# A change to a kernel

A Trainium2 kernel in Tile. Each change is traced through the code before it is run; then its result is given, and at the end why.

## The inputs

From the reference program:

~~~python
D_MODEL = 1024
BATCH = 1
SEQ = 512
DEPTH = 2
CHUNK = 64
EPS = 1e-6
A_HEADS = 4
A_WIDTH = D_MODEL
A_HEAD_DIM = A_WIDTH // A_HEADS
CONV_WIDTH = 4
B_HEADS = 8
B_WIDTH = D_MODEL
B_HEAD_DIM = B_WIDTH // B_HEADS
SB_BLOCK = 128
POOL_WINDOWS = (2, 4, 8, 16)
C_GROUPS = len(POOL_WINDOWS)
C_WIDTH = 2 * D_MODEL
C_GROUP_DIM = C_WIDTH // C_GROUPS
N_EVEN = (DEPTH + 1) // 2
N_ODD = DEPTH // 2
EVEN_SPLITS = [A_WIDTH] * 5 + [A_HEADS] * 2 + [B_WIDTH] * 4
EVEN_IN = sum(EVEN_SPLITS)
EVEN_OUT = A_WIDTH + B_WIDTH
ODD_IN = 2 * C_WIDTH
DEPTH_2 = 1
HQ_A = 8
HKV_A = 2
DH_A = 64
WINDOW = 128
BLOCK_A = 128
H_B = 4
DK_B = 128
DV_B = 256
GK_RANK = 16
GATE_NORMALIZER = 16.0
CHUNK_B = 64
SUB_B = 16
D_FF = 2816
CONV_W = 3
QA_W = HQ_A * DH_A
KVA_W = HKV_A * DH_A
QKB_W = H_B * DK_B
VB_W = H_B * DV_B
SPLITS = (QA_W, KVA_W, KVA_W, QKB_W, QKB_W, VB_W, VB_W, GK_RANK, D_MODEL, D_MODEL)
IN_W = QA_W + 2 * KVA_W + 2 * QKB_W + 2 * VB_W + GK_RANK + 2 * D_MODEL
def setup_inputs(seed=0):
    out = dict(first_inputs(seed))
    for name, value in second_inputs(seed + 1).items():
        if name != "x":
            out[name + "_2"] = value
    return out
def setup_inputs(seed=0):
    import zlib
    import numpy as np
    out = dict(_drawn_inputs(seed))
    spreads = {}
    factors = {'bias_i': 200.0,
     'head_norm_g': 3.841,
     'q_norm_g_2': 8.0,
     'k_norm_g_2': 8.0,
     'sinks_2': 200.0,
     'b_gk_2': 6.998,
     'gla_norm_g_2': 6.047,
     'conv_b_2': 8.0,
     'ln_ffn_g_2': 3.463}
    for name, (base, spread) in spreads.items():
        noise = np.random.default_rng([zlib.crc32(name.encode()), seed]).standard_normal(out[name].shape)
        drawn = base * np.exp(spread * noise) if base else spread * noise
        out[name] = jnp.asarray(drawn.astype(out[name].dtype))
    for name, factor in factors.items():
        out[name] = (out[name] * factor).astype(out[name].dtype)
    return out
~~~

## The kernel

This version passes the check below. Parts that the changes do not touch are left out, as marked.

~~~python
from collections import deque
from contextlib import ExitStack
import concourse.bass as bass
import concourse.tile as tile
from concourse import mybir
from concourse.masks import make_identity
from concourse._compat import with_exitstack
F32 = mybir.dt.float32
F32R = mybir.dt.float32r
BF16 = mybir.dt.bfloat16
U8 = mybir.dt.uint8
AF = mybir.ActivationFunctionType
ALU = mybir.AluOpType
AX = mybir.AxisListType
P = 128
T = 512
NT = 4
DM = 1024
KD = 8
EPS = 1e-6
NEG = -1.0e30
SLOTW = 528
PAD = 16
WINDOWS = (2, 4, 8, 16)
LEVELS = (64, 32, 16, 8, 4, 2, 1)
DFF = 2816
NFH = 11
MANUAL = False
NSLOTS = 44
NRAW = 3
NW = 4
@with_exitstack
def kernel_body(
    ctx: ExitStack,
    tc: tile.TileContext,
    x_d, pre_norm_g, post_norm_g, w_in_ab, conv_qk, bias_i, bias_f, head_norm_g, w_out_ab, w_in_c,
    pool_w, pool_scale, w_out_c, ln_mix_g, w_in_2, q_norm_g, k_norm_g, sinks, w_gk_up,
    b_gk, gla_norm_g, w_branch_a, w_branch_b, w_out_2, ln_ffn_g, w_ffn_in, conv_w,
    conv_b, w_ffn_out,
    out_d,
    stages=6,
):
    nc = tc.nc
    if MANUAL:
        ctx.enter_context(tc.manual_schedule())
    cp = ctx.enter_context(tc.tile_pool(name="cp", bufs=1))
    sb = ctx.enter_context(tc.tile_pool(name="sb", bufs=1))
    pp = ctx.enter_context(tc.tile_pool(name="pp", bufs=1, space=bass.MemoryType.PSUM))
    uid = [0]
    def nm(s):
        uid[0] += 1
        return f"{s}_{uid[0]}"
    def slot(s="s"):
        return sb.tile([P, SLOTW], F32, tag="slot", bufs=NSLOTS, name=nm(s))
    def accb():
        return pp.tile([P, T], F32, tag="acc", bufs=4, name=nm("acc"))
    def attb():
        return pp.tile([P, T], F32, tag="att", bufs=4, name=nm("att"))
    def small(w=8):
        return sb.tile([P, 40], F32, tag="small", bufs=12, name=nm("sm"))[:, :w]
    def R(ap):
        return ap.bitcast(F32R)
    def F(ap):
        return ap.bitcast(F32)
    def v4(ap, n=4):
        return ap.rearrange("p (a b) -> p a b", a=n)
    aset = [None, None]
    SETS = {AF.Exp: "le", AF.Ln: "le", AF.Sigmoid: "sig", AF.Silu: "silu", AF.Sqrt: "sqrt"}
    def act(out, in_, func, **kw):
        r = nc.scalar.activation(out, in_, func, **kw)
        if func in SETS:
            aset[0] = SETS[func]
        aset[1] = r
        return r
    def lnexp(after=None):
        if aset[0] == "le":
            return
        aset[0] = "le"
        with tc.issue_after((after or aset[1]).ins):
            nc.scalar.preload_act_table_set("natural_log_exp_and_others")
    tt = nc.vector.tensor_tensor
    stt = nc.vector.scalar_tensor_tensor
    ts_ = nc.vector.tensor_scalar
    mm = nc.tensor.matmul
    eps_c = cp.tile([P, 1], F32, tag="eps", name="eps_c")
    nc.vector.memset(eps_c, EPS)
    nc.scalar.preload_act_table_set("sqrt_and_others")
    ident = cp.tile([P, P], F32, tag="ident", name="ident")
    make_identity(nc, ident)
    def bcast_g(row_ap, eng=None):
        g = sb.tile([P, DM], F32, tag="gb", bufs=2, name=nm("gb"))
        (eng or nc.gpsimd).dma_start(g, row_ap.partition_broadcast(P))
        return g
    xs = [cp.tile([P, DM], F32, tag=f"x{i}", name=f"x{i}") for i in range(NT)]
    def load_x(i, eng):
        eng.dma_start(xs[i], x_d[0, i * P : (i + 1) * P, :])
    load_x(0, nc.sync)
    g_pre0 = bcast_g(pre_norm_g[0], nc.scalar)
    load_x(1, nc.sync)
    load_x(2, nc.scalar)
    load_x(3, nc.sync)
    junk = cp.tile([P, T], BF16, tag="junk", name="junk")
    col_of = {}
    cols = cp.tile([P, 3 * P], F32, tag="cols", name="cols")
    C = {}
    def col(name, j=0):
        c = col_of[name] + j
        return cols[:, c : c + 1]
    def load_consts():
        C["wg_raw"] = wg_raw = slot("wg_raw")
        nc.gpsimd.memset(wg_raw[:, 0 : 8 * 64], 0.0)
        wgv = wg_raw[:, 0 : 8 * 64].rearrange("p (k c) -> p k c", k=8)
        with nc.allow_non_contiguous_dma(reason="gate columns"):
            nc.sync.dma_start(wgv[:, :, 0:4], w_in_ab[0, :, 5120:5124].rearrange("(k p) c -> p k c", p=P))
            nc.sync.dma_start(wgv[:, :, 32:36], w_in_ab[0, :, 5124:5128].rearrange("(k p) c -> p k c", p=P))
        C["gbias"] = gbias = cp.tile([64, 1], F32, tag="gbias", name="gbias")
# ... lines 117 to 129 left out
        groups, cur, used = [], [], 0
        for name, ap, n in row_specs:
            if used + n > P:
                groups.append((cur, used))
                cur, used = [], 0
            cur.append((name, ap, n, used))
            used += n
        groups.append((cur, used))
        for gi, (lst, used) in enumerate(groups):
            rt = slot("rows")
            for name, ap, n, off in lst:
                col_of[name] = gi * P + off
                if name == "qn":
                    for r_, src in ((0, q_norm_g), (1, k_norm_g)):
                        for d_ in range(2):
                            nc.sync.dma_start(rt[off + r_ : off + r_ + 1, d_ * 64 : (d_ + 1) * 64], src)
                else:
                    nc.sync.dma_start(rt[off : off + n, 0:P], ap)
            pt = attb()
            nc.tensor.transpose(pt[:, :used], rt[:used, 0:P], ident[:used, :used])
            nc.vector.tensor_copy(cols[:, gi * P : gi * P + used], pt[:, :used])
        c = col_of["qn"]
        nc.vector.tensor_scalar(cols[:, c : c + 1], cols[:, c : c + 1], 0.125, None, ALU.mult)
        C["ones_c"] = ones_c = cp.tile([P, 1], F32, tag="ones", name="ones_c")
        nc.gpsimd.memset(ones_c, 1.0)
        C["negtri"] = negtri = cp.tile([P, P], F32, tag="negtri", name="negtri")
        nc.gpsimd.memset(negtri, -1.0)
        nc.gpsimd.affine_select(negtri, negtri, pattern=[[-1, P]], compare_op=ALU.is_gt, fill=0.0, base=0, channel_multiplier=1)
        C["negones"] = negones = cp.tile([P, P], F32, tag="negones", name="negones")
        nc.gpsimd.memset(negones, -1.0)
        C["triu"] = triu = cp.tile([P, P], F32, tag="triu", name="triu")
        nc.gpsimd.memset(triu, 1.0 / 16.0)
        nc.gpsimd.affine_select(triu, triu, pattern=[[1, P]], compare_op=ALU.is_ge, fill=0.0, base=0, channel_multiplier=-1)
        C["sel4"] = sel4 = slot("sel4")[:4, :T]
        nc.gpsimd.memset(sel4, 1.0)
        nc.gpsimd.affine_select(
            sel4.rearrange("p (a b) -> p a b", a=4), sel4.rearrange("p (a b) -> p a b", a=4),
            pattern=[[-1, 4], [0, P]], compare_op=ALU.is_equal, fill=0.0, base=0, channel_multiplier=1,
        )
    items = []
    bg = deque()
    pend = []
    def add(src, kt, cw, fn, pump=1):
        items.append((src, kt, cw, fn, pump))
    def pump(n=1):
        while n > 0 and bg:
            try:
                next(bg[0])
                n -= 1
            except StopIteration:
                bg.popleft()
    state = {"dma": 0, "split": 0, "n": 0, "free": NW}
    raws, splits = {}, {}
    anchor = []
    def do_dma():
        n = state["dma"]
        if n < len(items):
            src, kt, cw, fn, _ = items[n]
            if src is None:
                raws[n] = None
                state["dma"] += 1
                return
            raw = sb.tile([P, 1024], F32, tag="raw", bufs=NRAW, name=nm("raw"))
            rv = raw[:, : kt * cw].rearrange("p (k c) -> p k c", k=kt)
            nc.sync.dma_start(rv, src)
            raws[n] = raw
        state["dma"] += 1
    def do_split():
        n = state["split"]
        if n < len(items):
            if n >= state["dma"]:
                do_dma()
            src, kt, cw, fn, _ = items[n]
            raw = raws.pop(n)
            if raw is None:
                splits[n] = (None, None)
                state["split"] += 1
                return
            w = kt * cw
            wh = sb.tile([P, 1024], F32R, tag="wh", bufs=NW, name=nm("wh"))
            wl = sb.tile([P, 1024], F32R, tag="wl", bufs=NW, name=nm("wl"))
# ... lines 211 to 238 left out
    def split_ahead(lim):
        while state["split"] < min(len(items), lim) and state["free"] > 0:
            do_split()
    def mm3(ps, ah, al, bh, bl, start, stop):
        mm(ps, ah, bh, start=start, stop=False)
        mm(ps, ah, bl, start=False, stop=False)
        mm(ps, al, bh, start=False, stop=stop)
    def fm_src(W, r0, kt, c0, cw=P):
        return W[r0 : r0 + kt * P, c0 : c0 + cw].rearrange("(k p) c -> p k c", p=P)
    def mm_fm(ps, wh, wl, c0, xk, t0=0, t1=T):
        n = len(xk)
        for k in range(n):
            xh, xl = xk[k]
            mm3(ps[:, t0:t1], wh[:, k, c0 : c0 + P], wl[:, k, c0 : c0 + P], xh[:, t0:t1], xl[:, t0:t1], k == 0, k == n - 1)
    def add_fm(W, c0, xk, evac, pump_n=1):
        def fn(wh, wl):
            ps = accb()
            mm_fm(ps, wh, wl, 0, xk())
            evac(ps)
        add(fm_src(W, 0, KD, c0), KD, P, fn, pump_n)
    def add_fm_first(W, specs, xk):
        held = []
# ... lines 261 to 278 left out
        for j, (c0, evac) in enumerate(specs):
            add(fm_src(W, 0, KD, c0), KD, P, make(j, evac), 0)
    def run_pend():
        while pend:
            pend.pop(0)()
    def add_tm256(W, c0, xk, evac, pump_n=1, use_pend=False):
        held = []
        def f0(wh, wl):
            held.append((wh, wl))
            return 0
        def f1(wh, wl):
            held.append((wh, wl))
            x = xk()
            for b in range(2):
                ps = v4(accb(), 2)
                for j in range(2):
                    i = 2 * b + j
                    if use_pend and i == 3:
                        run_pend()
                    for k in range(KD):
                        h_, l_ = held[k // 4]
                        xh, xl = x[k]
                        sl = slice(i * P, (i + 1) * P)
                        mm3(ps[:, j, :], xh[:, sl], xl[:, sl], h_[:, k % 4, :], l_[:, k % 4, :], k == 0, k == KD - 1)
                evac(b, ps)
            return 2
        add(fm_src(W, 0, 4, c0, 256), 4, 256, f0, 0 if use_pend else pump_n)
        add(fm_src(W, 512, 4, c0, 256), 4, 256, f1, pump_n)
    def add_proj_tm(W, r0, kt, xk, half_cb, tail_cb=None, pump_n=1):
        chunks = [(k, min(2, kt - k)) for k in range(0, kt, 2)]
        nlast = 2
        for half in range(2):
            st = {}
            held = []
            def make(ci, half=half, st=st, held=held):
                k0, kn = chunks[ci]
                def go(i, wh, wl, k0, kn):
                    x = xk()
                    for k in range(kn):
                        xh, xl = x[k0 + k]
                        sl = slice(i * P, (i + 1) * P)
                        mm3(st["ps"][i], xh[:, sl], xl[:, sl], wh[:, k, :], wl[:, k, :], k0 + k == 0, k0 + k == kt - 1)
                def fn(wh, wl):
                    if ci == 0:
                        st["ps"] = [None] * NT
                    if ci < len(chunks) - nlast:
                        for i in range(NT):
                            if ci == 0:
                                st["ps"][i] = accb()
                            go(i, wh, wl, k0, kn)
                        return
                    held.append((wh, wl, k0, kn))
                    if ci == len(chunks) - 1:
                        for i in range(NT):
                            for h_ in held:
                                go(i, *h_)
                            half_cb(i, half, st["ps"][i])
                            if half == 1 and tail_cb is not None:
                                run_pend()
                                pend.append(tail_cb(i))
                        return len(held)
                    return 0
                return fn
            for ci, (k0, kn) in enumerate(chunks):
                add(
                    W[r0 + k0 * P : r0 + (k0 + kn) * P, half * 512 : half * 512 + 512].rearrange("(k p) c -> p k c", p=P),
                    kn, 512, make(ci), pump_n,
                )
    hT = {}
    def new_hT():
        h_ = sb.tile([P, KD, T], F32R, tag="hTh", bufs=1, name=nm("hTh"))
        l_ = sb.tile([P, KD, T], F32R, tag="hTl", bufs=1, name=nm("hTl"))
        hT["h"], hT["l"] = h_, l_
        hT["k"] = [(h_[:, k, :], l_[:, k, :]) for k in range(KD)]
    def hk():
        return hT["k"]
    def rstd(dst, ss, n):
        act(dst, ss, AF.Sqrt, bias=eps_c, scale=1.0 / n)
        nc.vector.reciprocal(dst, dst)
    def rstd_le(dst, ss, n, w):
        v, t_ = small(w), small(w)
        ts_(v, ss, 1.0 / n, EPS, ALU.mult, ALU.add)
        lnexp()
        act(t_, v, AF.Ln)
        act(dst, t_, AF.Exp, scale=-0.5)
        tt(t_, dst, dst, ALU.mult)
        tt(t_, t_, v, ALU.mult)
        ts_(t_, t_, -0.5, 1.5, ALU.mult, ALU.add)
        tt(dst, dst, t_, ALU.mult)
    def norm_tile(i, g):
        ss = small(1)
        xn = sb.tile([P, DM], F32, tag="xn", bufs=2, name=nm("xn"))
        act(xn, xs[i], AF.Square, accum_out=ss)
        rs = small(1)
        rstd(rs, ss, DM)
        stt(xn, xs[i], rs, g, ALU.mult, ALU.mult)
        def turn():
            if i == 0:
                new_hT()
            for b in range(2):
                pt = attb()
                for k in range(4):
                    nc.tensor.transpose(pt[:, k * P : (k + 1) * P], xn[:, (4 * b + k) * P : (4 * b + k + 1) * P], ident)
                hd = hT["h"][:, 4 * b : 4 * b + 4, i * P : (i + 1) * P]
                ld = hT["l"][:, 4 * b : 4 * b + 4, i * P : (i + 1) * P]
                last = act(hd, v4(pt), AF.Copy)
                tt(ld, v4(pt), F(hd), ALU.subtract)
            return last
        return turn
    def silu_all(lst):
        sg_ = []
        for a in lst:
            s = slot("sgm")
            last = act(s[:, :T], a[:, :T], AF.Sigmoid)
            sg_.append(s)
        lnexp(last)
        for a, s in zip(lst, sg_):
            tt(a[:, :T], a[:, :T], s[:, :T], ALU.mult)
    def split_fm(src, scale=None, hi=None):
        h_, l_ = slot("yh"), slot("yl")
        hv, lv = R(h_[:, :T]), R(l_[:, :T])
        if scale is None:
            act(hv, src, AF.Copy)
            tt(lv, src, F(hv), ALU.subtract)
        else:
            act(hv, src, AF.Copy, scale=scale)
            stt(lv, src, scale, F(hv), ALU.mult, ALU.subtract)
        return hv, lv
    def post_norm_cbs(g_post, g_next):
        ssq = {}
        yg = {}
        def half_cb(i, half, ps):
            if half == 0:
                ssq[i] = small(2)
                yg[i] = []
            act(junk[:, :T], ps, AF.Square, accum_out=ssq[i][:, half : half + 1])
            y = slot("yg")
            tt(y[:, :T], ps, g_post()[:, half * T : (half + 1) * T], ALU.mult)
            yg[i].append(y)
        def tail_cb(i):
            ss = small(1)
            tt(ss, ssq[i][:, 0:1], ssq[i][:, 1:2], ALU.add)
            rs = small(1)
            rstd(rs, ss, DM)
            for half in range(2):
                sl = slice(half * T, (half + 1) * T)
                stt(xs[i][:, sl], yg[i][half][:, :T], rs, xs[i][:, sl], ALU.mult, ALU.add)
            return norm_tile(i, g_next())
        return half_cb, tail_cb
    def resid_cbs(g_next):
        def half_cb(i, half, ps):
            sl = slice(half * T, (half + 1) * T)
            tt(xs[i][:, sl], ps, xs[i][:, sl], ALU.add)
        def tail_cb(i):
            return norm_tile(i, g_next())
        return half_cb, tail_cb
    gt = {}
    def layer_even():
        W = w_in_ab[0]
# ... lines 438 to 443 left out
        def gates(wh, wl):
            wgh = sb.tile([P, 1024], F32R, tag="wh", bufs=NW, name="wgh")
            wgl = sb.tile([P, 1024], F32R, tag="wl", bufs=NW, name="wgl")
            act(wgh[:, :512], C["wg_raw"][:, :512], AF.Copy)
            tt(wgl[:, :512], C["wg_raw"][:, :512], F(wgh[:, :512]), ALU.subtract)
            gps = accb()
            for k in range(KD):
                xh, xl = hk()[k]
                mm3(gps[:64, :], wgh[:, k * 64 : (k + 1) * 64], wgl[:, k * 64 : (k + 1) * 64], xh, xl, k == 0, k == KD - 1)
            G, a_, b_ = slot("G"), slot("ga"), slot("gb_")
            Gv, av, bv = G[:64, :T], a_[:64, :T], b_[:64, :T]
            act(Gv, gps[:64, :], AF.Identity, bias=C["gbias"])
            lnexp(act(av, Gv, AF.Abs))
            act(av, av, AF.Exp, scale=-1.0)
            act(av, av, AF.Ln, bias=1.0)
            stt(av, Gv, 0.0, av, ALU.min, ALU.subtract)
            onesr = slot("onesr")
            nc.gpsimd.memset(onesr[:64, :T], 1.0)
            nc.vector.tensor_tensor_scan(bv, onesr[:64, :T], av, 0.0, ALU.mult, ALU.add)
            B4, C4 = slot("B4"), slot("C4")
            C["M4"] = M4 = slot("M4")[:4, :T]
# ... lines 465 to 478 left out
        def conv(ps, m):
            a = slot("cv")
            act(a[:, :T], ps, AF.Copy, scale=col("conv_qk", 3 * 16 + m))
            for k in range(3):
                s = 3 - k
                stt(a[:, s:T], ps[:, : T - s], col("conv_qk", k * 16 + m), a[:, s:T], ALU.mult, ALU.add)
            return a
        def mlstm_items(h):
            q, k, v, o, z = [], [], [], [], []
            def conv_to(lst, m):
                return lambda ps: lst.append(conv(ps, m))
            def to_tm(lst, func):
                def ev(b, ps):
                    s = slot("tm")
                    act(v4(s[:, :T], 2), ps, func)
                    lst.append(s)
                return ev
            def conv_last(ps):
                k.append(conv(ps, 8 + 2 * h + 1))
                silu_all(q + k)
# ... lines 499 to 525 left out
            def rest():
                hx = [slot("hx"), slot("hx")]
                ss = small(4)
                for i in range(NT):
                    ps = attb()
                    for s in range(i + 1):
                        mm(ps[:, :256], sc[s][:, (i - s) * P : (i - s + 1) * P], v[s // 2][:, (s % 2) * 256 : (s % 2) * 256 + 256],
                           start=s == 0, stop=s == i)
                    for s in range(i + 1):
                        mm(ps[:, 256:257], sc[s][:, (i - s) * P : (i - s + 1) * P], C["ones_c"], start=s == 0, stop=s == i)
                    dn = small(1)
                    act(dn, ps[:, 256:257], AF.Abs)
                    tt(dn, dn, C["gcol"][:, i, 32 + h : 33 + h], ALU.max)
                    nc.vector.reciprocal(dn, dn)
                    dst = hx[i // 2][:, (i % 2) * 256 : (i % 2) * 256 + 256]
                    stt(dst, ps[:, :256], dn, o[i // 2][:, (i % 2) * 256 : (i % 2) * 256 + 256], ALU.mult, ALU.mult)
                    act(junk[:, :256], dst, AF.Square, accum_out=ss[:, i : i + 1])
                    yield
                rs = small(4)
                rstd_le(rs, ss, 256, 4)
                for i in range(NT):
                    dst = hx[i // 2][:, (i % 2) * 256 : (i % 2) * 256 + 256]
                    stt(dst, dst, rs[:, i : i + 1], z[i // 2][:, (i % 2) * 256 : (i % 2) * 256 + 256], ALU.mult, ALU.mult)
                yield
                for j in range(2):
                    pt = attb()
                    for i in range(NT):
                        nc.tensor.transpose(
                            pt[:, i * P : (i + 1) * P], hx[i // 2][:, (i % 2) * 256 + j * P : (i % 2) * 256 + (j + 1) * P], ident
                        )
                    y[2 * h + j] = split_fm(pt, col("hn", 2 * h + j))
                    yield
            def ev_v(b, ps):
                to_tm(v, AF.Copy)(b, ps)
                if b == 0:
                    bg.append(scores())
            def ev_z(b, ps):
                to_tm(z, AF.Copy)(b, ps)
                if b == 1:
                    for s in o:
                        act(s[:, :T], s[:, :T], AF.Sigmoid)
                    silu_all(z)
                    bg.append(rest())
            add_tm256(W, 2048 + h * 256, hk, ev_v)
            add_tm256(W, 3072 + h * 256, hk, to_tm(o, AF.Copy))
            add_tm256(W, 4096 + h * 256, hk, ev_z)
        QB, KB, VB, ZB = 5128, 6152, 7176, 8200
        def stick_items(pr):
            q, k, v, z = [], [], [], []
            def cp_to(lst, func, scale=1.0):
                def ev(ps):
                    s = slot("st")
                    act(s[:, :T], ps, func, scale=scale)
                    lst.append(s)
                return ev
            def head(hh):
                A = {}
                Rs = slot("Rs")
                for s in range(NT - 1, -1, -1):
                    n = T - s * P
                    zp = attb()
                    mm(zp[:, :n], k[hh][:, s * P : (s + 1) * P], q[hh][:, s * P : T], start=True, stop=True)
                    l_ = slot("l")
                    lnexp(act(l_[:, :n], zp[:, :n], AF.Abs))
                    act(l_[:, :n], l_[:, :n], AF.Exp, scale=-1.0)
                    act(l_[:, :n], l_[:, :n], AF.Ln, bias=1.0)
                    sp = slot("sp")
                    stt(sp[:, :n], zp[:, :n], 0.0, l_[:, :n], ALU.max, ALU.add)
                    stt(l_[:, :n], zp[:, :n], 0.0, l_[:, :n], ALU.min, ALU.subtract)
                    nc.gpsimd.affine_select(
                        sp[:, :P], sp[:, :P], pattern=[[1, P]], compare_op=ALU.is_gt, fill=0.0, base=0, channel_multiplier=-1
                    )
                    yield
                    ap = attb()
                    if s < NT - 1:
                        mm(ap[:, :n], C["negtri"], sp[:, :n], start=True, stop=False)
                        mm(ap[:, P:n], C["negones"], Rs[:, (s + 1) * P : T], start=False, stop=True)
                    else:
                        mm(ap[:, :n], C["negtri"], sp[:, :n], start=True, stop=True)
                    if s > 0:
                        nc.gpsimd.tensor_copy(Rs[:, s * P : (s + 1) * P], sp[:, :P])
                        if s < NT - 1:
                            tt(Rs[:, (s + 1) * P : T], Rs[:, (s + 1) * P : T], sp[:, P:n], ALU.add)
                    tt(l_[:, :n], ap[:, :n], l_[:, :n], ALU.add)
                    act(l_[:, :n], l_[:, :n], AF.Exp)
                    nc.gpsimd.affine_select(
                        l_[:, :P], l_[:, :P], pattern=[[1, P]], compare_op=ALU.is_gt, fill=0.0, base=0, channel_multiplier=-1
                    )
                    A[s] = l_
                    yield
                o = attb()
                for s in range(NT):
                    mm(o[:, s * P : T], v[s // 2][:, (s % 2) * 256 + hh * P : (s % 2) * 256 + (hh + 1) * P], A[s][:, : T - s * P],
                       start=s == 0, stop=s == NT - 1)
                yt = slot("yt")
                tt(yt[:, :T], o, z[hh][:, :T], ALU.mult)
                y[8 + 2 * pr + hh] = split_fm(yt[:, :T])
                yield
            c0 = pr * 256
            for j in range(2):
                add_fm(W, QB + c0 + j * P, hk, cp_to(q, AF.Copy, 128.0 ** -0.5), 3)
            for j in range(2):
                add_fm(W, KB + c0 + j * P, hk, cp_to(k, AF.Copy), 3)
            def ev_v(b, ps):
                s = slot("tm")
                act(v4(s[:, :T], 2), ps, AF.Copy)
                v.append(s)
            add_tm256(W, VB + c0, hk, ev_v, 3)
            for j in range(2):
                def ev_z(ps, j=j):
                    cp_to(z, AF.Copy)(ps)
                    if j == 1:
                        silu_all(z)
                        bg.append(head(0))
                        bg.append(head(1))
                add_fm(W, ZB + c0 + j * P, hk, ev_z, 3)
        for h in range(4):
            mlstm_items(h)
        for pr in range(4):
            stick_items(pr)
        gp, gn = {}, {}
        def load_g(wh=None, wl=None):
            pass
        half_cb, tail_cb = post_norm_cbs(lambda: gt["post0"], lambda: gt["pre1"])
        first = len(items)
        add_proj_tm(w_out_ab[0], 0, 16, lambda: y, half_cb, tail_cb, 3)
        gp["first"] = first
        hook(first, lambda: (gt.__setitem__("post0", bcast_g(post_norm_g[0])), gt.__setitem__("pre1", bcast_g(pre_norm_g[1]))))
    hooks = {}
    def hook(n, f):
        src, kt, cw, fn, pm = items[n]
        def fn2(wh, wl):
            f()
            return fn(wh, wl)
        items[n] = (src, kt, cw, fn2, pm)
    def layer_odd():
        W = w_in_c[0]
        rc = {}
        mixed = [None] * 16
        def consts():
            it = cp.tile([P, PAD], F32, tag="rc_it", name="rc_it")
            nc.gpsimd.iota(it, pattern=[[1, PAD]], base=1, channel_multiplier=0, allow_small_or_imprecise_dtypes=True)
            for g, w in enumerate(WINDOWS):
                r = cp.tile([P, PAD], F32, tag=f"rc{g}", name=f"rc{g}")
                nc.vector.tensor_scalar(r, it, float(w), None, ALU.min)
                nc.vector.reciprocal(r, r)
                rc[g] = r
        pooled = {}
        zs = {}
        def ev_p(m):
            g = m // 4
            w = WINDOWS[g]
            def ev(ps):
                if not rc:
                    consts()
                p_ = slot("p")
                nc.gpsimd.memset(p_[:, :PAD], 0.0)
                act(p_[:, PAD : PAD + T], ps, AF.Copy)
                cur, d, lo = p_, 1, 1
                while d < w:
                    nx = slot("ps")
                    tt(nx[:, lo : PAD + T], cur[:, lo : PAD + T], cur[:, lo - d : PAD + T - d], ALU.add)
                    cur, d = nx, 2 * d
                    lo = lo + d
                o = slot("po")
                stt(o[:, :T], cur[:, PAD : PAD + T], 1.0 / w, p_[:, PAD : PAD + T], ALU.mult, ALU.subtract)
                t_ = small(PAD)
                tt(t_, cur[:, PAD : 2 * PAD], rc[g], ALU.mult)
                tt(o[:, :PAD], t_, p_[:, PAD : 2 * PAD], ALU.subtract)
                pooled[m] = split_fm(o[:, :T])
            return ev
        def ev_z(m):
            def ev(ps):
                s = slot("z")
                act(s[:, :T], ps, AF.Silu)
                zs[m] = s
            return ev
        def p_items(g):
            for m in range(4 * g, 4 * g + 4):
                add_fm(W, m * P, hk, ev_p(m), 0)
        def z_items(g):
            for m in range(4 * g, 4 * g + 4):
                add_fm(W, 2048 + m * P, hk, ev_z(m), 0)
        def mix_items(g):
            def make(e2):
                def fn(wh, wl):
                    xk = [pooled[4 * g + k] for k in range(4)]
                    for j in range(2):
                        m = 4 * g + 2 * e2 + j
                        ps = accb()
                        mm_fm(ps, wh, wl, j * P, xk)
                        yt = slot("yt")
                        stt(yt[:, :T], ps, col("pscale", m), zs[m][:, :T], ALU.mult, ALU.mult)
                        mixed[m] = split_fm(yt[:, :T])
                return fn
            for e2 in range(2):
                add(fm_src(pool_w[0, g], 0, 4, e2 * 256, 256), 4, 256, make(e2), 0)
        add_fm_first(W, [(m * P, ev_p(m)) for m in range(3)], hk)
        add_fm(W, 3 * P, hk, ev_p(3), 0)
        p_items(1)
        z_items(0)
        mix_items(0)
        p_items(2)
        z_items(1)
        mix_items(1)
        p_items(3)
        z_items(2)
        mix_items(2)
        z_items(3)
        mix_items(3)
        half_cb, tail_cb = post_norm_cbs(lambda: gt["post1"], lambda: gt["mix"])
        first = len(items)
        add_proj_tm(w_out_c[0], 0, 16, lambda: mixed, half_cb, tail_cb, 0)
        hook(first, lambda: (gt.__setitem__("post1", bcast_g(post_norm_g[1])), gt.__setitem__("mix", bcast_g(ln_mix_g[0]))))
    b2 = {}
    def block2_consts():
        mb = cp.tile([P, T], BF16, tag="swam", name="swam")
        mf = slot("mf")
        nc.gpsimd.memset(mf[:, :256], 0.0)
        nc.gpsimd.affine_select(mf[:, :256], mf[:, :256], pattern=[[-1, 256]], compare_op=ALU.is_ge, fill=NEG, base=P, channel_multiplier=1)
        nc.gpsimd.affine_select(mf[:, :256], mf[:, :256], pattern=[[1, 256]], compare_op=ALU.is_gt, fill=NEG, base=0, channel_multiplier=-1)
        nc.gpsimd.tensor_copy(mb[:, 0:256], mf[:, :256])
        nc.gpsimd.tensor_copy(mb[:, 256:512], mf[:, :256])
        b2["mask"] = mb
        ib = cp.tile([P, P], BF16, tag="identb", name="identb")
        nc.gpsimd.tensor_copy(ib, ident)
        b2["identb"] = ib
        sk = cp.tile([P, 8], F32, tag="sinks", name="sinks_b")
        nc.gpsimd.dma_start(sk, sinks[0].partition_broadcast(P))
        b2["sinks"] = sk
        lm = cp.tile([P, len(LEVELS), 64], U8, tag="lmask", name="lmask")
        for li, L in enumerate(LEVELS):
            f = slot("lmf")
            nc.gpsimd.memset(f[:, :64], 1.0)
            fv = f[:, :64].rearrange("p (n l) -> p n l", l=L)
            nb = 64 // L
            nc.gpsimd.affine_select(fv, fv, pattern=[[-2 * L, nb], [0, L]], compare_op=ALU.is_ge, fill=0.0, base=0, channel_multiplier=1)
            nc.gpsimd.affine_select(fv, fv, pattern=[[2 * L, nb], [0, L]], compare_op=ALU.is_ge, fill=0.0, base=L - 1, channel_multiplier=-1)
            nc.gpsimd.tensor_copy(lm[:, li, :], f[:, :64])
        b2["lm"] = lm
    def layer_two():
        W = w_in_2[0]
        QA, KA, QB, KB, VB, RB, LR, GA, GB = 0, 512, 768, 1280, 1792, 2816, 3840, 3856, 4880
# ... lines 769 to 773 left out
        def ev_qa(c):
            def ev(b, ps):
                for j in range(2):
                    i = 2 * b + j
                    if c == 0:
                        q[i] = slot("q")
                    act(q[i][:, c * 256 : (c + 1) * 256], ps[:, j, :], AF.Copy)
            return ev
        def ev_kv(b, ps):
            kv[b] = slot("kv")
            act(v4(kv[b][:, :T], 2), ps, AF.Copy)
            if b == 1:
                bg.append(swa())
# ... lines 787 to 866 left out
            def post(i, nmx, sums, ops):
                es = small(8)
                tt(es, sk8, nmx, ALU.add)
                act(es, es, AF.Exp)
                tt(es, es, sums, ALU.add)
                nc.vector.reciprocal(es, es)
                y_ = slot("ya")
                tt(v4(y_[:, :T], 8), v4(ops, 8), es.unsqueeze(2).to_broadcast([P, 8, 64]), ALU.mult)
                yt.append(y_)
# ... lines 876 to 908 left out
            def gates():
                for i in range(NT):
                    g_ = attb()
                    mm(g_, lr[:17, i * P : (i + 1) * P], up[:17, :T], start=True, stop=True)
                    a = slot("ls")
                    lnexp(act(a[:, :T], g_, AF.Abs))
                    act(a[:, :T], a[:, :T], AF.Exp, scale=-1.0)
                    act(a[:, :T], a[:, :T], AF.Ln, bias=1.0)
                    stt(a[:, :T], g_, 0.0, a[:, :T], ALU.min, ALU.subtract)
                    ls[i] = a
                    yield
            bg.append(gates())
        def gla_items(h):
            qk, v, r = [], [], []
            def ev_to(scale):
                def ev(ps):
                    s = slot("qk")
                    act(s[:, :T], ps, AF.Copy, scale=scale)
                    qk.append(s)
                return ev
            def ev_v(b, ps):
                s = slot("v")
                act(v4(s[:, :T], 2), ps, AF.Copy)
                v.append(s)
            def ev_r(b, ps):
                s = slot("r")
                act(v4(s[:, :T], 2), ps, AF.Copy)
                r.append(s)
                if b == 1:
                    silu_all(r)
                    bg.append(gla())
            def gla():
# ... lines 941 to 950 left out
                A = slot("A")
                tt(v4(A[:, :T]), v4(dp), ident.unsqueeze(1).to_broadcast([P, NT, P]), ALU.mult)
                yield
                for li, L in enumerate(LEVELS):
                    nb = T // (2 * L)
                    bv = b_[:, :T].rearrange("p (n two l) -> p n two l", two=2, l=L)
                    E = slot("E")
# ... lines 958 to 1039 left out
        add_tm256(W, QA, hk, ev_qa(0), 1, use_pend=True)
        add_tm256(W, QA + 256, hk, ev_qa(1), 1)
        add_tm256(W, KA, hk, ev_kv, 1)
        add(fm_src(W, 0, KD, LR, 16), KD, 16, lr_fn, 1)
        for h in range(4):
            gla_items(h)
        sg = {}
        def ev_g(key):
            def ev(ps):
                s = slot("sg")
                act(s[:, :T], ps, AF.Copy)
                sg[key] = s
            return ev
        for m in range(8):
            add_fm(W, GA + m * P, hk, ev_g(("a", m)), 3)
        for m in range(8):
            add_fm(W, GB + m * P, hk, ev_g(("b", m)), 3)
        mg = []
        def br_a(m2):
            def fn(wh, wl):
                pump(1000)
                if m2 == 0:
                    sg["after"] = aset[1]
                for j in range(2):
                    m = 2 * m2 + j
                    ps = accb()
                    mm_fm(ps, wh, wl, j * P, ya)
                    s = sg[("a", m)]
                    with tc.issue_after(sg["after"].ins):
                        act(s[:, :T], s[:, :T], AF.Sigmoid)
                    tt(s[:, :T], ps, s[:, :T], ALU.mult)
            return fn
        def br_b(m):
            def fn(wh, wl):
                ps = accb()
                mm_fm(ps, wh, wl, 0, yb)
                s = sg[("b", m)]
                with tc.issue_after(sg["after"].ins):
                    act(s[:, :T], s[:, :T], AF.Sigmoid)
                tt(s[:, :T], ps, s[:, :T], ALU.mult)
                tt(s[:, :T], s[:, :T], sg[("a", m)][:, :T], ALU.add)
                mg.append(split_fm(s[:, :T]))
            return fn
        for m2 in range(4):
            add(fm_src(w_branch_a[0], 0, 4, m2 * 256, 256), 4, 256, br_a(m2), 0)
            for j in range(2):
                add(fm_src(w_branch_b[0], 0, KD, (2 * m2 + j) * P), KD, P, br_b(2 * m2 + j), 0)
        half_cb, tail_cb = resid_cbs(lambda: gt["ffn"])
        first = len(items)
        add_proj_tm(w_out_2[0], 0, KD, lambda: mg, half_cb, tail_cb, 0)
        hook(first, lambda: gt.__setitem__("ffn", bcast_g(ln_ffn_g[0])))
        gs = {}
        av = {}
        def ev_a(m):
            def ev(ps):
                a = slot("a")
                act(a[:, :T], ps, AF.Identity, scale=col("cw", 2 * 22 + m), bias=col("cb", m))
                for k in range(2):
                    s = 2 - k
                    stt(a[:, s:T], ps[:, : T - s], col("cw", k * 22 + m), a[:, s:T], ALU.mult, ALU.add)
                act(a[:, :T], a[:, :T], AF.Silu)
                av[m] = a
            return ev
        def ev_u(m):
            def ev(ps):
                a = av.pop(m)
                tt(a[:, :T], ps, a[:, :T], ALU.mult)
                gs[m] = split_fm(a[:, :T])
            return ev
        for f in range(2):
# ... lines 1110 to 1113 left out
            if f == 0:
                add_fm_first(w_ffn_in[0], seq[:3], hk)
                seq = seq[3:]
            for c0, ev in seq:
                add_fm(w_ffn_in[0], c0, hk, ev, 0)
            if f == 0:
                half_cb, _ = resid_cbs(None)
                add_proj_tm(w_ffn_out[0], 0, NFH, lambda: [gs[m] for m in range(NFH)], half_cb, None, 0)
            else:
                half_cb0, _ = resid_cbs(None)
                def half_cb(i, half, ps):
                    half_cb0(i, half, ps)
                    sl = slice(half * T, (half + 1) * T)
                    nc.sync.dma_start(out_d[0, i * P : (i + 1) * P, sl], xs[i][:, sl])
                add_proj_tm(w_ffn_out[0], NFH * P, NFH, lambda: [gs[NFH + m] for m in range(NFH)], half_cb, None, 0)
    layer_even()
    if stages >= 2:
# ... lines 1131 to 1134 left out
    if stages < 3:
        for i in range(NT):
            nc.sync.dma_start(out_d[0, i * P : (i + 1) * P, :], xs[i])
_INS = ['x', 'pre_norm_g', 'post_norm_g', 'w_in_ab', 'conv_qk', 'bias_i', 'bias_f', 'head_norm_g', 'w_out_ab', 'w_in_c',
        'pool_w', 'pool_scale', 'w_out_c', 'ln_mix_g_2', 'w_in_2', 'q_norm_g_2', 'k_norm_g_2', 'sinks_2', 'w_gk_up_2',
        'b_gk_2', 'gla_norm_g_2', 'w_branch_a_2', 'w_branch_b_2', 'w_out_2', 'ln_ffn_g_2', 'w_ffn_in_2', 'conv_w_2',
        'conv_b_2', 'w_ffn_out_2']
_OUTS = [((1, 512, 1024), 'float32')]
def kernel(**inputs):
# ... lines 1144 to 1150 left out
    for name in _INS:
        a = _np.ascontiguousarray(inputs[name])
        arrays[f"in_{name}_dram"] = a
        args.append(nc.dram_tensor(f"in_{name}_dram", a.shape, _mybir.dt.from_np(a.dtype), kind="ExternalInput").ap())
    for i, (shape, dtype) in enumerate(_OUTS):
        dt = _mybir.dt.from_np(_np.dtype(dtype))
        args.append(nc.dram_tensor(f"out_{i}_dram", shape, dt, kind="ExternalOutput").ap())
# ... lines 1158 to 1163 left out
~~~

## The check

Each version is built for the chip and then run in the instruction-level simulator with its race detector on. The run must end, and the outputs must be finite and agree with the reference within bounds. A version can fail by a data race, a semaphore race, a deadlock, NaN or inf, wrong values, a read of memory that it has not written, or a refusal by the build. The simulator fills memory that was never written with NaN and refuses most reads of bytes that still belong to an earlier tile. Tile gives a tile its slot at its first write; tiles of one tag take their slots in the order in which the code first writes them, while other ready work may be reordered; a deadlock over slots is found when the kernel is built.

## Change 1, to the kernel above

~~~diff
--- before.py
+++ after.py
@@ -28,7 +28,7 @@
 MANUAL = False
 NSLOTS = 44
 NRAW = 3
-NW = 4
+NW = 3
 @with_exitstack
 def kernel_body(
     ctx: ExitStack,
@@ -157,6 +157,10 @@
         nc.gpsimd.affine_select(negtri, negtri, pattern=[[-1, P]], compare_op=ALU.is_gt, fill=0.0, base=0, channel_multiplier=1)
         C["negones"] = negones = cp.tile([P, P], F32, tag="negones", name="negones")
         nc.gpsimd.memset(negones, -1.0)
+        for n_ in ("negtri",):
+            r_ = cp.tile([P, P], F32R, tag=n_ + "_r", name=n_ + "_r")
+            nc.vector.tensor_copy(r_, C[n_])
+            C[n_ + "_r"] = r_
         C["triu"] = triu = cp.tile([P, P], F32, tag="triu", name="triu")
         nc.gpsimd.memset(triu, 1.0 / 16.0)
         nc.gpsimd.affine_select(triu, triu, pattern=[[1, P]], compare_op=ALU.is_ge, fill=0.0, base=0, channel_multiplier=-1)
@@ -394,9 +398,9 @@
         lnexp(last)
         for a, s in zip(lst, sg_):
             tt(a[:, :T], a[:, :T], s[:, :T], ALU.mult)
-    def split_fm(src, scale=None, hi=None):
+    def split_fm(src, scale=None, n=T):
         h_, l_ = slot("yh"), slot("yl")
-        hv, lv = R(h_[:, :T]), R(l_[:, :T])
+        hv, lv = R(h_[:, :n]), R(l_[:, :n])
         if scale is None:
             act(hv, src, AF.Copy)
             tt(lv, src, F(hv), ALU.subtract)
@@ -572,11 +576,13 @@
         QB, KB, VB, ZB = 5128, 6152, 7176, 8200
         def stick_items(pr):
             q, k, v, z = [], [], [], []
-            def cp_to(lst, func, scale=1.0):
+            last = {}
+            def ev_qk(lst, j, scale=None):
                 def ev(ps):
-                    s = slot("st")
-                    act(s[:, :T], ps, func, scale=scale)
-                    lst.append(s)
+                    lst.append(split_fm(ps, scale))
+                    if "qk" not in last:
+                        last["qk"] = slot("qk3")
+                    act(last["qk"][:, j * P : (j + 1) * P], ps[:, 3 * P : T], AF.Copy, scale=1.0 if scale is None else scale)
                 return ev
             def head(hh):
                 A = {}
@@ -584,7 +590,11 @@
                 for s in range(NT - 1, -1, -1):
                     n = T - s * P
                     zp = attb()
-                    mm(zp[:, :n], k[hh][:, s * P : (s + 1) * P], q[hh][:, s * P : T], start=True, stop=True)
+                    if s < NT - 1:
+                        kl, ql = slice(s * P, (s + 1) * P), slice(s * P, T)
+                        mm3(zp[:, :n], k[hh][0][:, kl], k[hh][1][:, kl], q[hh][0][:, ql], q[hh][1][:, ql], True, True)
+                    else:
+                        mm(zp[:, :n], last["qk"][:, (2 + hh) * P : (3 + hh) * P], last["qk"][:, hh * P : (hh + 1) * P], start=True, stop=True)
                     l_ = slot("l")
                     lnexp(act(l_[:, :n], zp[:, :n], AF.Abs))
                     act(l_[:, :n], l_[:, :n], AF.Exp, scale=-1.0)
@@ -595,10 +605,13 @@
                     nc.gpsimd.affine_select(
                         sp[:, :P], sp[:, :P], pattern=[[1, P]], compare_op=ALU.is_gt, fill=0.0, base=0, channel_multiplier=-1
                     )
+                    if s < NT - 1:
+                        sph, spl = split_fm(sp[:, :n], None, n)
                     yield
                     ap = attb()
                     if s < NT - 1:
-                        mm(ap[:, :n], C["negtri"], sp[:, :n], start=True, stop=False)
+                        mm(ap[:, :n], C["negtri_r"], sph, start=True, stop=False)
+                        mm(ap[:, :n], C["negtri_r"], spl, start=False, stop=False)
                         mm(ap[:, P:n], C["negones"], Rs[:, (s + 1) * P : T], start=False, stop=True)
                     else:
                         mm(ap[:, :n], C["negtri"], sp[:, :n], start=True, stop=True)
@@ -611,29 +624,33 @@
                     nc.gpsimd.affine_select(
                         l_[:, :P], l_[:, :P], pattern=[[1, P]], compare_op=ALU.is_gt, fill=0.0, base=0, channel_multiplier=-1
                     )
-                    A[s] = l_
+                    A[s] = split_fm(l_[:, :n], None, n) if s < NT - 1 else l_
                     yield
                 o = attb()
-                for s in range(NT):
-                    mm(o[:, s * P : T], v[s // 2][:, (s % 2) * 256 + hh * P : (s % 2) * 256 + (hh + 1) * P], A[s][:, : T - s * P],
-                       start=s == 0, stop=s == NT - 1)
+                for s in range(NT - 1):
+                    vs = slice((s % 2) * 256 + hh * P, (s % 2) * 256 + (hh + 1) * P)
+                    mm3(o[:, s * P : T], v[s // 2][0][:, vs], v[s // 2][1][:, vs], A[s][0], A[s][1], s == 0, False)
+                mm(o[:, 3 * P : T], last["v"][:, hh * P : (hh + 1) * P], A[NT - 1][:, :P], start=False, stop=True)
                 yt = slot("yt")
                 tt(yt[:, :T], o, z[hh][:, :T], ALU.mult)
                 y[8 + 2 * pr + hh] = split_fm(yt[:, :T])
                 yield
             c0 = pr * 256
             for j in range(2):
-                add_fm(W, QB + c0 + j * P, hk, cp_to(q, AF.Copy, 128.0 ** -0.5), 3)
+                add_fm(W, QB + c0 + j * P, hk, ev_qk(q, j, 128.0 ** -0.5), 3)
             for j in range(2):
-                add_fm(W, KB + c0 + j * P, hk, cp_to(k, AF.Copy), 3)
+                add_fm(W, KB + c0 + j * P, hk, ev_qk(k, 2 + j), 3)
             def ev_v(b, ps):
-                s = slot("tm")
-                act(v4(s[:, :T], 2), ps, AF.Copy)
-                v.append(s)
+                v.append(split_fm(ps.rearrange("p a b -> p (a b)")))
+                if b == 1:
+                    last["v"] = slot("v3")
+                    act(last["v"][:, :256], ps[:, 1, :], AF.Copy)
             add_tm256(W, VB + c0, hk, ev_v, 3)
             for j in range(2):
                 def ev_z(ps, j=j):
-                    cp_to(z, AF.Copy)(ps)
+                    s = slot("st")
+                    act(s[:, :T], ps, AF.Copy)
+                    z.append(s)
                     if j == 1:
                         silu_all(z)
                         bg.append(head(0))
~~~

### Trace

**Step 1. The hunks.**
- `NW = 3`: tags `wh` and `wl` go from four to three buffers of 4096 bytes each, and `state["free"]` starts at 3.
- `C["negtri_r"]`: a new [128,128] F32R constant of 512 bytes per partition, copied on VectorE.
- `split_fm(src, scale, n=T)`: width becomes a parameter; it still takes two tiles of tag `slot`.
- `ev_qk`: each q or k becomes a split pair; one `qk3` slot per pair of heads keeps the last 128 tokens in F32.
- `zp`: `mm3` for s = 2, 1, 0 and a plain `mm` from `qk3` for s = 3.
- `sp`: an additional split `sph, spl` for s < 3.
- `ap`: two matmuls with `negtri_r`, then the `negones` one.
- `A[s]`: a split pair for s < 3.
- `o`: `mm3` for s = 0..2, plain `mm` with `last["v"]` for s = 3.
- Projections: v becomes two split pairs plus a `v3` slot; `ev_z` is written out in place.

**Step 2. NW = 3.** Are there enough weight buffers for what is held? `add_proj_tm` has `nlast = 2`, `add_tm256` holds two, and both `add_fm_first` calls with printed arguments pass three specs. Three items held together just fit three buffers. `gates` additionally takes `wgh` and `wgl` from the same tags, with no visible charge to `state["free"]`. How many splits are ahead at that moment lies in `do_split` and `run_items`, which are partly left out. This stays open and carries no weight.

**Step 3. `negtri_r`.** Does it read finished bytes? `C["negtri"]` is set by a memset and an `affine_select` above the loop; the copy follows in code, and Tile orders that read after those writes. The name `C["negtri_r"]` is stored in `load_consts`, as `negtri` is. The VectorE copy is SBUF to SBUF, and its output tile is F32R. Space grows by 512 bytes while two buffers of 4096 go. Closed.

**Step 4. The operands.** `ev_qk` reads PSUM `ps[:, 3 * P : T]`, 128 columns, into `last["qk"]` at j = 0, 1 for q and 2, 3 for k. `head` uses `(2 + hh)` and `hh`: for hh = 1 k at 384..512 and q at 128..256, which match. In `split_fm(ps, 128.0 ** -0.5)` the scale is an immediate in both `act` and `stt`, and `stt` has one PSUM input and one SBUF input. The scale is applied to q alone, as before.

For v, `ps` is `v4(accb(), 2)`, [128,2,256]; its rearrangement to 512 columns matches `src`. At b = 1, `ps[:, 1, :]` is token tile 3, which is what s = 3 needs. No index fault here.

**Step 5. Accumulation.** In `ap`, s = 2 has n = 256: the first `mm` starts over all 256 columns, the second adds there, and `negones` adds columns 128..256. In `o`, s = 0 starts over all 512 columns; s = 1 and 2 add to 128..512 and 256..512; the final `mm` adds 384..512 and stops. The Trainium skill's page "PSUM — Partial Sum Buffer" says that a matmul without the first flag adds where the written bit is set; the first matmul covered every column. Correct.

**Step 6. Slots that stay live.** Can tag `slot`, `NSLOTS = 44`, hold the larger working set? Every entry of `y` is a `split_fm` pair. The four mlstm heads give y[0..7], 16 slots. Each stick pair adds two entries, 4 slots. All are read by `add_proj_tm(w_out_ab[0], 0, 16, lambda: y, ...)` over two halves, so none is released during the stick items.

Old counts for pair 3: 16 + 12 = 28 for y, plus q 2, k 2, v 2, z 2, a total of 36, plus two `sgm` = 38. In head 0: Rs 1, up to four l, one sp, so at most 42. The old code fits.

**Step 7. The new set, pair 0 to pair 3.** One pair now holds q 2×2 = 4, k 4, `qk3` 1, v 4, `v3` 1, z 2: 16 slots.
- Pair 0: 16 for y + 16 = 32. There is room for a head.
- Pair 1: 20 + 16 = 36. In head 0: Rs 37; s = 3 keeps l, 38; s = 2 takes l 39, sp 40, split 42, later leaves A[2] as two, 40; s = 1 takes l, sp, two split = 44, just the limit, then leaves A[1], 42. At s = 0 the `zp` `mm3` is the last reader of q[0] and k[0], which frees four. By itself the pair fits, without overlap.
- Pair 2: 24 + 16 = 40, `sgm` 42 and back to 40. Head 0: Rs 41; s = 3: l 42, sp 43, and back to 42 once sp is used, with l kept as A[3]. At s = 2: l 43, sp 44, and `split_fm(sp[:, :n], None, n)` asks for `yh`, 45, and `yl`, 46.
- Pair 3: 28 + 16 = 44 before the two `sgm` of `silu_all(z)`.

**Step 8. Could something be released for slot 45?** In pair 2 at s = 2, q[0] and k[0] are still read at s = 1 and 0; q[1], k[1] and `qk3` wait for `head(1)`, appended to `bg` behind `head(0)`; v, `v3`, z and A[3] wait for `o`; Rs is read at s = 2 by `negones` and updated later; l becomes A[2]; sp is the source of the split itself. The y entries wait for the output projection. Every release comes from an instruction after the blocked write.

Could the scheduler bring those releases forward? Tiles of one tag are first written in code order, so any later l, sp or `yh` stays behind this one. The `ap` of s = 2 needs `sph`, and later `att` tiles are behind it in their tag, so the s = 1 and s = 0 `zp` that would free q[0] and k[0] cannot pass it either. Blocked.

**Step 9. Does the unseen pumping rescue it?** Overlap between pairs, driven by `pump_n = 3`, only adds live slots of the next pair to those above; it cannot lower the y count. Should mlstm constants still live, the count rises. Even with each pair's heads fully finished first, pair 3 alone needs 44 + `sgm`: the z product needs the `sgm` tile, and q, k and v are freed only by heads that are coded after it. The excess does not depend on the left-out lines.

**Step 10. Remaining places.** `F(hv)` and the narrowed `hv` cover `[:n]` in both writing and reading; `A[s][0]` is n wide and matches `o[:, s * P : T]`. `rest`, `layer_odd` and the printed second-block calls use the default n = 512. No further fault is seen.

**Step 11. Weighing.** The numerics and operands trace correctly. The possible `gates` question on `wh` is undecided. The certain fault is the slot count: 46 tiles wanted of 44 in the third pair and again in the fourth, with every release behind the blocked write. The forecast is a deadlock over slots, found while the kernel is built.

Verdict before the run: it deadlocks (chance of passing: 4 in 100).

### Result

The version deadlocked.

~~~text
DeadlockException: Deadlock detected!
Tile gb_1312_7563 (needed by I-7564, InstDMACopy from kernel.py::92) is waiting for a slot of tag 'gb' of pool 'sb' (bufs=2); all of that tag's slots are held by gb_804_4990, gb_805_4992.
Tile sp_583_3894 (needed by I-3895, InstTensorScalarPtr from kernel.py::603) is waiting for a slot of tag 'slot' of pool 'sb' (bufs=44); all of that tag's slots are held by Rs_561_3803, l_563_3806, l_582_3890, qk3_459_3291, qk3_575_3867, st_551_3757, st_556_3790, v3_546_3724, yh_162_1176, yh_172_1293, yh_254_1905, yh_260_1920, yh_342_2532, yh_352_2649, yh_409_2985, yh_412_2994, yh_457_3287, yh_475_3366, yh_489_3415, yh_493_3446, yh_509_3515, yh_537_3612, yh_541_3667, yh_544_3720, yh_573_3863, yh_579_3882, yl_163_1177, yl_173_1294, yl_255_1906, yl_261_1921, yl_343_2533, yl_353_2650, yl_410_2986 [cut]
Tile wh_663_4302 (needed by I-4304, InstActivation from kernel.py::70) is waiting for a slot of tag 'wh' of pool 'sb' (bufs=3); all of that tag's slots are held by wh_611_4027, wh_627_4096, wh_641_4144.
Tile raw_670_4339 (needed by I-4340, InstDMACopy from kernel.py::198) is waiting for a slot of tag 'raw' of pool 'sb' (bufs=3); all of that tag's slots are held by raw_640_4142, raw_655_4192, raw_665_4306.
Tile acc_659_4247 (needed by I-4248, InstMatmult from kernel.py::247) is waiting for a slot of tag 'acc' of pool 'pp' (bufs=4); all of that tag's slots are held by acc_590_3917, acc_608_3997, acc_624_4066, acc_656_4194.
If the tiles on a line above must be live at the same time, raise bufs= for their tag or give some of them another tag.
  line 1175, in kernel: with _tile.TileContext(nc) as tc:
~~~

## Trying a fix

Steps 7 to 9 found it, though overlap brings it forward: sp_583 is head 0's s = 1 in pair 1, beside qk3_575 of pair 2. The holder list is cut. The repair needs fewer live `slot` tiles, no pair overlap, and the room freed by NW = 3.

~~~diff
--- before.py
+++ after.py
@@ -27,5 +27,5 @@
 NFH = 11
 MANUAL = False
-NSLOTS = 44
+NSLOTS = 47
 NRAW = 3
 NW = 3
@@ -399,7 +399,11 @@
         for a, s in zip(lst, sg_):
             tt(a[:, :T], a[:, :T], s[:, :T], ALU.mult)
-    def split_fm(src, scale=None, n=T):
-        h_, l_ = slot("yh"), slot("yl")
-        hv, lv = R(h_[:, :n]), R(l_[:, :n])
+    def split_fm(src, scale=None, n=T, in_xn=False):
+        if in_xn:
+            w_ = sb.tile([P, DM], F32, tag="xn", bufs=2, name=nm("yx"))
+            hv, lv = R(w_[:, :n]), R(w_[:, T : T + n])
+        else:
+            h_, l_ = slot("yh"), slot("yl")
+            hv, lv = R(h_[:, :n]), R(l_[:, :n])
         if scale is None:
             act(hv, src, AF.Copy)
@@ -558,5 +562,5 @@
                             pt[:, i * P : (i + 1) * P], hx[i // 2][:, (i % 2) * 256 + j * P : (i % 2) * 256 + (j + 1) * P], ident
                         )
-                    y[2 * h + j] = split_fm(pt, col("hn", 2 * h + j))
+                    y[2 * h + j] = split_fm(pt, col("hn", 2 * h + j), T, h == 0)
                     yield
             def ev_v(b, ps):
@@ -580,4 +584,6 @@
             def ev_qk(lst, j, scale=None):
                 def ev(ps):
+                    if "qk" not in last:
+                        pump(1000)
                     lst.append(split_fm(ps, scale))
                     if "qk" not in last:
@@ -625,10 +631,11 @@
                         l_[:, :P], l_[:, :P], pattern=[[1, P]], compare_op=ALU.is_gt, fill=0.0, base=0, channel_multiplier=-1
                     )
-                    A[s] = split_fm(l_[:, :n], None, n) if s < NT - 1 else l_
+                    A[s] = l_
                     yield
                 o = attb()
                 for s in range(NT - 1):
                     vs = slice((s % 2) * 256 + hh * P, (s % 2) * 256 + (hh + 1) * P)
-                    mm3(o[:, s * P : T], v[s // 2][0][:, vs], v[s // 2][1][:, vs], A[s][0], A[s][1], s == 0, False)
+                    ah, al = split_fm(A[s][:, : T - s * P], None, T - s * P)
+                    mm3(o[:, s * P : T], v[s // 2][0][:, vs], v[s // 2][1][:, vs], ah, al, s == 0, False)
                 mm(o[:, 3 * P : T], last["v"][:, hh * P : (hh + 1) * P], A[NT - 1][:, :P], start=False, stop=True)
                 yt = slot("yt")
~~~

Pair 3 now starts a head with 24 y slots and 16 of its own; at s = 1 Rs, two A, l, sp and one split make 47, exactly the limit. Three slots cost 6336 of the 7680 bytes freed. The xn tiles end at chunk 0 of the second half, before norm_tile wants them. Zero margin, the left-out lines and numerics behind the deadlock remain the risks. Chance of passing: 80 in 100.

The patched version passed the check.

The run confirms that the patched version builds and computes correctly; it was not run on a chip. It cures the fault: the holders are fewer and the tag is larger. It gives up interleaving pairs in code and the early split of `A[s]`. "no pair overlap" is too strong: with the other hunks and no added `pump(1000)`, three steps of the heads per item would peak at 44 of the 47 slots in pr = 1. In pr = 2 they would reach 48, in head 1 at s = 1 beside the q, k and `qk3` of pr = 3. That pace is inferred from the argument 3 and the tile numbers in the message; the lines that call `pump` are left out. No run tested a hunk alone.

## Why change 1 failed

By the check's stated rule, tiles of one tag take their slots in code order, so a blocked first write also blocks every later one of that tag. A shortage is a deadlock when every release it needs waits for the blocked write, directly or through other tags and data. One slot each for q, k, v and `A[s]` left room for the next pair's projections before the change.

On a chip. The build stops while the instructions are being ordered, so no program exists and nothing reaches a chip.

The trace in hindsight. The forecast of a deadlock was right; steps 7 to 9 decided it.

Step 11 is false on the place: "46 tiles wanted of 44 in the third pair and again in the fourth". The build stops earlier, in pr = 1 at s = 1. There y takes 20 slots, the pair's own tiles 16, Rs, A[3], the split A[2] and l 5, and the first q split and `qk3` of pr = 2 another 3: 44, with sp the 45th. Step 7's count for that pair holds without overlap, and step 9 foresaw overlap raising a count without forming it.

Step 2's doubt on `gates` did not bite: the patched version passes with `NW = 3`. It also keeps the constant and the operands of steps 3 and 4, and its values agree.

To carry over. When a change makes more tiles of one tag live, as high and low pairs in place of single tiles do, recount the live tiles at the deepest step of each background generator, including those that the next group's projections write while it is still running.
